# A change to a kernel

A Trainium2 kernel in Tile for eight cores. Each change is traced through the code before it is run; then its result is given, and at the end why.

## The inputs

From the reference program:

~~~python
D_MODEL = 1024
BATCH = 1
SEQ = 512
DEPTH = 2
DEC_BATCH = 1
DEC_SEQ = 256
PAST_LEN = 128
N_META = 16
BLOCK = 128
WINDOW = 128
N_HEADS = 8
N_KV_HEADS = 2
GQA_GROUP = N_HEADS // N_KV_HEADS
HEAD_DIM = 64
Q_DIM = N_HEADS * HEAD_DIM
KV_DIM = N_KV_HEADS * HEAD_DIM
POOL_DIM = D_MODEL // 2
POOL_WINDOWS = (2, 4, 8, 16)
N_POOL_GROUPS = len(POOL_WINDOWS)
POOL_GROUP = POOL_DIM // N_POOL_GROUPS
IN_DIM = Q_DIM + 2 * KV_DIM + POOL_DIM
MIX_DIM = Q_DIM + POOL_DIM
N_FOURIER_GROUPS = 4
FOURIER_GROUP = D_MODEL // N_FOURIER_GROUPS
D_FF = 2816
N_EVEN = (DEPTH + 1) // 2
N_ODD = DEPTH // 2
EPS = 1e-6
NEG_INF = -1e30
kernel_name = "hybrid_bidir_swa_pool_fnet_encoder"
_drawn_inputs = setup_float32
def setup_float32(seed: int = 0) -> dict:
    key = jax.random.key(0)
    ks = jax.random.split(key, 20)
    f32 = jnp.float32
    def nrm(k, shape, scale):
        return jax.random.normal(k, shape, f32) * scale
    def gain(k, shape):
        return 1.0 + 0.02 * jax.random.normal(k, shape, f32)
    return {
        "x_prompt": nrm(ks[0], (BATCH, SEQ, D_MODEL), 1.0),
        "x_sample": nrm(ks[1], (DEC_BATCH, DEC_SEQ, D_MODEL), 1.0),
        "meta_tokens": nrm(ks[2], (N_META, D_MODEL), 1.0),
        "norm_ffn1": gain(ks[3], (DEPTH, D_MODEL)),
        "ffn1_w_gate": nrm(ks[4], (DEPTH, D_MODEL, D_FF), D_MODEL ** -0.5),
        "ffn1_w_up": nrm(ks[5], (DEPTH, D_MODEL, D_FF), D_MODEL ** -0.5),
        "ffn1_w_down": nrm(ks[6], (DEPTH, D_FF, D_MODEL), D_FF ** -0.5),
        "norm_mix": gain(ks[7], (DEPTH, D_MODEL)),
        "w_in_ap": nrm(ks[8], (N_EVEN, D_MODEL, IN_DIM), D_MODEL ** -0.5),
        "attn_sink": nrm(ks[9], (N_EVEN, N_HEADS), 0.5),
        "pool_w": nrm(ks[10], (N_EVEN, N_POOL_GROUPS, POOL_GROUP, POOL_GROUP), POOL_GROUP ** -0.5),
        "pool_scale": gain(ks[11], (N_EVEN, POOL_DIM)),
        "w_out_ap": nrm(ks[12], (N_EVEN, MIX_DIM, D_MODEL), MIX_DIM ** -0.5),
        "w_out_fourier": nrm(ks[13], (N_ODD, D_MODEL, D_MODEL), D_MODEL ** -0.5),
        "norm_ffn2": gain(ks[14], (DEPTH, D_MODEL)),
        "ffn2_w_gate": nrm(ks[15], (DEPTH, D_MODEL, D_FF), D_MODEL ** -0.5),
        "ffn2_w_up": nrm(ks[16], (DEPTH, D_MODEL, D_FF), D_MODEL ** -0.5),
        "ffn2_w_down": nrm(ks[17], (DEPTH, D_FF, D_MODEL), D_FF ** -0.5),
        "norm_final": gain(ks[18], (D_MODEL,)),
    }
def setup_float32(seed=0):
    import zlib
    import numpy as np
    out = dict(_drawn_inputs(seed))
    spreads = {}
    factors = {'norm_ffn1': 5.222,
     'norm_mix': 3.657,
     'attn_sink': 60.352,
     'pool_scale': 5.024,
     'norm_ffn2': 6.078,
     'norm_final': 8.391}
    for name, (base, spread) in spreads.items():
        noise = np.random.default_rng([zlib.crc32(name.encode()), seed]).standard_normal(out[name].shape)
        drawn = base * np.exp(spread * noise) if base else spread * noise
        out[name] = __import__('jax').numpy.asarray(drawn.astype(out[name].dtype))
    for name, factor in factors.items():
        out[name] = (out[name] * factor).astype(out[name].dtype)
    return out
def setup_inputs():
    return {k: jnp.asarray(v).astype(jnp.bfloat16) for k, v in setup_float32(0).items()}
~~~

## The kernel

This version passes the check below. Parts that the changes do not touch are left out, as marked.

~~~python
import math
import ml_dtypes
import numpy as np
import concourse.bass as bass
import concourse.tile as tile
from concourse import mybir
BF = mybir.dt.bfloat16
F32 = mybir.dt.float32
I32 = mybir.dt.int32
AF = mybir.ActivationFunctionType
ALU = mybir.AluOpType
ALL = ("core_a", "core_b", "hbm")
GROUPS = [list(range(8))]
EPS = 1e-6
D = 1024
FF = 352
MT = [(0, 128), (128, 128), (256, 96)]
CH = [
    dict(name="P1", seq=0, pos=0, T=256, tiles=[(0, 128), (128, 128)]),
    dict(name="P2", seq=0, pos=256, T=272, tiles=[(0, 128), (128, 128), (256, 16)]),
    dict(name="S", seq=1, pos=0, T=272, tiles=[(0, 128), (128, 128), (256, 16)]),
]
SEQS = [528, 272]
SEQ_TILES = [[(128 * i, min(128, L - 128 * i)) for i in range((L + 127) // 128)] for L in SEQS]
# ... lines 25 to 40 left out
def _bf(a):
    return np.ascontiguousarray(np.asarray(a, dtype=np.float64).astype(np.float32).astype(ml_dtypes.bfloat16))
def _dft(n, rows, cols, scale, fn):
    k = (np.outer(rows, cols) % n).astype(np.float64)
    return fn(2 * np.pi * k / n) * scale
def _consts():
# ... lines 47 to 52 left out
    c["slopes"] = np.ascontiguousarray(np.tile((2.0 ** -(np.arange(8) + 1.0))[:, None, None], (1, 128, 1)).astype(np.float32))
# ... lines 54 to 72 left out
    pb = np.zeros((8, 128, nt, 144))
    for r in range(8):
        w = (2, 4, 8, 16)[r // 2]
        j = 0
        for s, L in enumerate(SEQS):
            B = np.zeros((L, L))
# ... lines 79 to 90 left out
def kernel(tc, ins, outs):
    nc = tc.nc
    cst = {k: nc.inline_tensor(v, name="kc_" + k) for k, v in _consts().items()}
    pools = []
    def pool(name, bufs, psum=False):
        cm = tc.psum_pool(name=name, bufs=bufs) if psum else tc.sbuf_pool(name=name, bufs=bufs)
        pools.append(cm)
        return cm.__enter__()
    P = pool("persist", 1)
    X = pool("xload", 3)
    W = pool("work", 3)
    W2 = pool("work2", 2)
    PG = pool("pg", 2, True)
    PD = pool("pd", 3, True)
    PM = pool("pm", 1, True)
    def dma(out, in_, eng=None):
        return (eng or nc.sync).dma_start(out=out, in_=in_)
    def load(name, shape, dt, src, eng=None, tag=None):
        t = P.tile(shape, dt, name=name, tag=tag, bufs=3) if tag else P.tile(shape, dt, name=name)
        dma(t[:], src, eng)
        return t
    def x_rows(ch, off, n):
        src = ins["x_sample"]
        a = ch["pos"] + off
        parts = []
        if a < 16:
            parts.append((0, 16 - a, ins["meta_tokens"][a:16, :]))
            parts.append((16 - a, n - (16 - a), src[0, 0 : a + n - 16, :]))
        else:
            parts.append((0, n, src[0, a - 16 : a - 16 + n, :]))
        return parts
    xt = {}
    def load_x(ci):
        for ti, (o, n) in enumerate(CH[ci]["tiles"]):
            t = X.tile([128, D], BF, name="xt", tag="xt", bufs=6)
            for p0, pn, src in x_rows(CH[ci], o, n):
                dma(t[p0 : p0 + pn, :], src)
            xt[ci, ti] = t
    wg, wu, wd = {}, {}, {}
    def load_w(f, l, which):
        k = (f, l)
        if which == "g":
            wg[k] = load("wg%d%d" % k, [128, 8, FF], BF, ins["ffn%d_w_gate" % f][l].rearrange("(k p) f -> p k f", p=128), tag="wg")
        elif which == "u":
            wu[k] = load("wu%d%d" % k, [128, 8, FF], BF, ins["ffn%d_w_up" % f][l].rearrange("(k p) f -> p k f", p=128), tag="wu")
        else:
            t = P.tile([128, 3, D], BF, name="wd%d%d" % k, tag="wd", bufs=3)
            src = ins["ffn%d_w_down" % f][l]
            dma(t[:, 0:2, :], src[0:256, :].rearrange("(k p) f -> p k f", p=128))
            dma(t[0:96, 2, :], src[256:352, :])
            wd[k] = t
    ident = P.tile([128, 128], BF, name="ident")
    grow = P.tile([8, 128], BF, name="grow")
    growb = P.tile([9, 128], BF, name="growb")
    gcol = P.tile([128, 17], F32, name="gcol")
    grow1 = P.tile([1, 128], BF, name="grow1")
    gcol1 = P.tile([128, 1], F32, name="gcol1")
    tiny = P.tile([1, 2], F32, name="tiny")
# ... lines 149 to 156 left out
    xs = [P.tile([128, 3, 128], BF, name="xs%d" % i) for i in range(2)]
    gcol0 = P.tile([128, 9], F32, name="gcol0")
# ... lines 159 to 171 left out
    zeros = P.tile([128, 512], BF, name="zeros")
    nc.vector.memset(zeros[:], 0.0)
    ones = P.tile([128, 1], BF, name="ones")
    nc.vector.memset(ones[:], 1.0)
    hb = [P.tile([128, 8, c["T"] + 4], BF, name="hb" + c["name"]) for c in CH]
    own = [P.tile([128, c["T"] + 4], BF, name="own" + c["name"]) for c in CH]
    send = [P.tile([128, 8, c["T"]], BF, name="send" + c["name"]) for c in CH]
    recv = [P.tile([128, 8, c["T"]], BF, name="recv" + c["name"]) for c in CH]
    h = [P.tile([128, c["T"]], F32, name="h" + c["name"]) for c in CH]
    rbc = [None] * 3
    rtok = [None] * 3
    bg = []
    owner = []
    vt = [P.tile([128, 3], F32, name="v" + c["name"]) for c in CH]
    def drip(n=1):
        for _ in range(min(n, len(bg))):
            bg.pop(0)()
    def flush():
        drip(len(bg))
        del owner[:]
    def merge(old):
        new = bg[:]
        del bg[:]
        while old or new:
            if old:
                bg.append(old.pop(0))
            if new:
                bg.append(new.pop(0))
    def rsqrt_steps(v, outs_):
        d = {}
        def t(k, dt=F32):
            d[k] = W2.tile([128, 3], dt, name="n" + k, tag="n" + k)
            return d[k]
        def f1():
            nc.vector.tensor_single_scalar(t("s", I32)[:], v[:].bitcast(I32), 1, op=ALU.logical_shift_right)
        def f2():
            nc.vector.tensor_scalar(t("y")[:].bitcast(I32), d["s"][:], -1.0, float(0x5F3759DF), op0=ALU.mult, op1=ALU.add)
        def f3():
            nc.vector.tensor_tensor(t("a")[:], d["y"][:], d["y"][:], op=ALU.mult)
        def f4():
            nc.vector.tensor_tensor(t("b")[:], d["a"][:], v[:], op=ALU.mult)
        def f5():
            nc.vector.tensor_scalar(t("c")[:], d["b"][:], 0.375, -1.25, op0=ALU.mult, op1=ALU.add)
        def f6():
            nc.vector.tensor_tensor(t("d")[:], d["c"][:], d["b"][:], op=ALU.mult)
        def f7():
            for o in outs_:
                nc.vector.scalar_tensor_tensor(o[:], in0=d["d"][:], scalar=1.875, in1=d["y"][:], op0=ALU.add, op1=ALU.mult)
        return [f1, f2, f3, f4, f5, f6, f7]
    def finish_stats(ci):
        owner.append(ci)
        r = W.tile([128, 3], F32, name="rt", tag="rt%d" % ci, bufs=2)
        rh = W.tile([128, 3], BF, name="rh", tag="rh%d" % ci, bufs=2)
        rtok[ci] = (r, rh)
        bg.extend(rsqrt_steps(vt[ci], [rh, r]))
    def seed_stats(ci, src):
        bg.append(lambda: nc.vector.tensor_scalar(vt[ci][:], src[:], 1.0 / D, EPS, op0=ALU.mult, op1=ALU.add))
    def prep_gains():
        ps = PM.tile([128, 16], F32, name="psg0", tag="pm")
        nc.tensor.matmul(ps[:, :8], grow[:], ident[:8, :8], start=True, stop=True)
        nc.vector.tensor_copy(gcol0[:, :8], ps[:, :8])
    def prep_gain0():
        ps = PG.tile([128, 512], F32, name="psg2", tag="g")
        nc.tensor.matmul(ps[:, 0:1], grow[:], ident[:8, bass.ds(pid_p, 1)], start=True, stop=True)
        nc.vector.tensor_copy(gcol0[:, 8:9], ps[:, 0:1])
    def prep_gains2():
        ps = PM.tile([128, 16], BF, name="psg1", tag="pm")
        nc.tensor.transpose(ps[:, :9], growb[:], ident[:9, :9])
        nc.vector.tensor_copy(gcol[:, 8:17], ps[:, :9])
    sst = [P.tile([128, 3], F32, name="ss" + c["name"]) for c in CH]
    for t in sst:
        nc.vector.memset(t[:], 0.0)
    def pro_square(ci, ti):
        n = CH[ci]["tiles"][ti][1]
        x = xt[ci, ti]
        junk = W2.tile([128, D], BF, name="junk", tag="junk")
        if ti == 0:
            nc.vector.tensor_tensor_reduce(junk[:n, :], x[:n, :], x[:n, :], 1.0, 0.0, ALU.mult, ALU.add, sst[ci][:n, ti : ti + 1])
        else:
            nc.scalar.activation(junk[:n, :], x[:n, :], AF.Square, accum_out=sst[ci][:n, ti : ti + 1])
    def pro_stats(ci):
        seed_stats(ci, sst[ci])
        finish_stats(ci)
    def pro_transpose(ci, ti):
        o, n = CH[ci]["tiles"][ti]
        x = xt[ci, ti]
        ps = PD.tile([128, 8, 128], BF, name="pst", tag="pd")
        ps2 = PG.tile([128, 8, 128], BF, name="pst2", tag="u") if ti == 1 else ps
        for k in range(8):
            nc.tensor.transpose((ps if k < 4 else ps2)[:, k, :n], x[:n, 128 * k : 128 * k + 128], ident[:n, :n])
        return ps, ps2
    def pro_evac(ci, ti, ps, k0=0, k1=8):
        o, n = CH[ci]["tiles"][ti]
        if k0 > 0 or k1 == 8:
            nc.vector.tensor_tensor(hb[ci][:, k0:k1, o : o + n], ps[:, k0:k1, :n], gcol0[:, k0:k1].unsqueeze(2).broadcast_to([128, k1 - k0, n]), op=ALU.mult)
            drip()
        else:
            for k in range(k0, k1):
                nc.scalar.activation(hb[ci][:, k, o : o + n], ps[:, k, :n], AF.Copy, scale=gcol0[:, k : k + 1])
    def pro_all(ci):
        nt = len(CH[ci]["tiles"])
        pss = [pro_transpose(ci, t) for t in range(nt)]
        pro_evac(ci, 1, pss[1][0], 0, 4)
        pro_evac(ci, 0, pss[0][0])
        if nt == 3:
            pro_evac(ci, 2, pss[2][0])
        pro_evac(ci, 1, pss[1][1], 4, 8)
    def pro_resid(ci):
        ch = CH[ci]
        ps2 = PM.tile([128, 512], BF, name="pst2", tag="pm") if ci == 2 else PD.tile([128, 512], BF, name="pst2", tag="pd")
        for ti, (o, n) in enumerate(ch["tiles"]):
            src = xt[ci, ti][:n, bass.ds(pid_p * 128, 128)] if ci == 2 else xs[ci][:n, ti, :]
            nc.tensor.transpose(ps2[:, o : o + n], src, ident[:n, :n])
        nc.scalar.copy(h[ci][:], ps2[:, : ch["T"]])
    def exchange_rs(ci):
        with tc.collective(replica_groups=GROUPS, shared_outs=[recv[ci][:]], sems=1, stream="c%d" % ci) as cc:
            inc = cc.remote_dma_broadcast_einops(recv[ci][:], send[ci][:], remote_sem=cc.sems[0], rearrange="R p S f -> S p R f")
            cc.wait_inc(cc.sems[0], inc, acquire=[recv[ci][:]])
    def exchange_ag(ci):
        with tc.collective(replica_groups=GROUPS, shared_outs=[hb[ci][:]], sems=1, stream="c%d" % ci) as cc:
            inc = cc.remote_dma_broadcast_einops(hb[ci][:], own[ci][:], remote_sem=cc.sems[0], repeat="R p f -> S p R f")
            cc.wait_inc(cc.sems[0], inc, acquire=[hb[ci][:]])
    relieve = [False]
    def publish1(ci, gain):
        T = CH[ci]["T"]
        sq = W.tile([128, 272], BF, name="sq", tag="sq")
        nc.scalar.activation(sq[:, :T], h[ci][:], AF.Square)
        if relieve[0]:
            nc.scalar.activation(own[ci][:, :T], h[ci][:], AF.Copy, scale=gain)
        else:
            nc.vector.tensor_scalar(own[ci][:, :T], h[ci][:], gain, None, op0=ALU.mult)
        return sq
    def token_sums(tl, sq, dst):
        ps = PM.tile([128, 4], F32, name="pss", tag="pm")
        nt = len(tl)
        n0 = tl[0][1]
        full = sum(1 for _, n in tl if n == n0)
        for i, (o, n) in enumerate(tl):
            nc.tensor.matmul(ps[:n, i : i + 1], sq[:, o : o + n], ones[:], start=True, stop=True)
        cp = nc.vector.tensor_copy
        cp(dst[:n0, 0:full], ps[:n0, :full])
        if full < nt:
            n = tl[-1][1]
            cp(dst[:n, full:nt], ps[:n, full:nt])
    def publish2(ci, sq, mirrored=False):
        T = CH[ci]["T"]
        if mirrored:
            tl = CH[ci]["tiles"]
            nt = len(tl)
            ps = PM.tile([128, 512], F32, name="pmir", tag="pm") if ci == 2 else PD.tile([128, 512], F32, name="pmir", tag="pd")
# ... lines 322 to 330 left out
            token_sums(CH[ci]["tiles"], sq, own[ci][:, T : T + 4])
        exchange_ag(ci)
    def norm_stats(ci, mix=False):
        T = CH[ci]["T"]
        old = []
        if mix:
            old = bg[:]
            del bg[:]
        else:
            flush()
        sv = W.tile([128, 3], F32, name="nsv", tag="nsv%d" % ci, bufs=2)
        bg.append(lambda: nc.vector.tensor_reduce(sv[:], hb[ci][:, :, T : T + 3].rearrange("p r t -> p t r"), axis=mybir.AxisListType.X, op=ALU.add))
        seed_stats(ci, sv)
        finish_stats(ci)
        merge(old)
    def norm_bc(ci):
        ch = CH[ci]
        if ci in owner:
            flush()
        rh = rtok[ci][1]
        pb = PM.tile([128, 512], F32, name="prb", tag="pm")
        for i, (o, n) in enumerate(ch["tiles"]):
            nc.tensor.matmul(pb[:, o : o + n], rh[:n, i : i + 1].broadcast_to([n, 128]), ident[:n, :n], start=True, stop=True)
        b = W.tile([128, 272], F32, name="rb", tag="rb%d" % ci, bufs=1)
        nc.scalar.copy(b[:, : ch["T"]], pb[:, : ch["T"]])
        rbc[ci] = b
    scl = [0.5] * 3
    def ffn(ci, f, l, tags={}, late=False, gfirst=False, hooks={}, dve_evac=(2, 5), tanh=False):
        scl[ci] = 0.25 if tanh else 0.5
        T = CH[ci]["T"]
        key = (f, l)
        act = W2.tile([128, 3, 272], BF, name="act", tag="act")
        pgs, pus, pds, tg = {}, {}, {}, {}
        def hook(n):
            for fn in hooks.get(n, ()):
                fn()
        def gate(mi):
            m0, mn = MT[mi]
            pgs[mi] = pg = PG.tile([128, 512], F32, name="psg", tag="g")
            for k in range(8):
                if mi == 2 and k == 7:
                    hook("h2")
                nc.tensor.matmul(pg[:mn, :T], wg[key][:, k, m0 : m0 + mn], hb[ci][:, k, :T], start=k == 0, stop=k == 7)
        def up(mi):
            m0, mn = MT[mi]
            pus[mi] = pu = PG.tile([128, 512], F32, name="psu", tag="u")
            for k in range(8):
                nc.tensor.matmul(pu[:mn, :T], wu[key][:, k, m0 : m0 + mn], hb[ci][:, k, :T], start=k == 0, stop=k == 7)
        sg = {}
        def et(mi):
            m0, mn = MT[mi]
            sg[mi] = s = W.tile([128, 272], F32, name="sg", tag="sg")
            t = W.tile([128, 272], F32, name="tg", tag="tg")
            nc.vector.tensor_tensor(t[:mn, :T], pgs[mi][:mn, :T], rbc[ci][:mn, :T], op=ALU.mult)
            drip()
            if tanh:
                tg[mi] = t
                nc.scalar.activation(s[:mn, :T], t[:mn, :T], AF.Tanh, scale=0.5)
            else:
                nc.scalar.activation(s[:mn, :T], t[:mn, :T], AF.Silu)
        def eu(mi):
            m0, mn = MT[mi]
            if tanh:
                u = W.tile([128, 272], F32, name="sg2", tag="sg2")
                nc.vector.scalar_tensor_tensor(u[:mn, :T], in0=sg[mi][:mn, :T], scalar=1.0, in1=tg[mi][:mn, :T], op0=ALU.add, op1=ALU.mult)
                drip()
                sg[mi] = u
            nc.vector.tensor_tensor(act[:mn, mi, :T], pus[mi][:mn, :T], sg[mi][:mn, :T], op=ALU.mult)
            drip()
        def down(m, k0, k1):
            if k0 == 0:
                if m in tags:
                    pds[m] = PG.tile([128, 512], F32, name="psd", tag=tags[m])
                elif m < 3 or m > 4:
                    pds[m] = PD.tile([128, 512], F32, name="psd", tag="pd")
                else:
                    pds[m] = PG.tile([128, 512], F32, name="psd", tag="gu"[m - 3])
            for ki in range(k0, k1):
                kn = MT[ki][1]
                nc.tensor.matmul(pds[m][:, :T], wd[key][:kn, ki, 128 * m : 128 * m + 128], act[:kn, ki, :T], start=ki == 0, stop=ki == 2)
        def evac(m):
            if m in dve_evac:
                nc.vector.tensor_copy(send[ci][:, m, :], pds[m][:, :T])
                drip()
            else:
                nc.scalar.copy(send[ci][:, m, :], pds[m][:, :T])
# ... lines 417 to 463 left out
    def reduce_a(ci):
        T = CH[ci]["T"]
        a = W2.tile([128, 4, 272], BF, name="ra", tag="ra", bufs=1)
        nc.vector.tensor_tensor(a[:, :, :T], recv[ci][:, 0:4, :], recv[ci][:, 4:8, :], op=ALU.add)
        drip()
        b = W2.tile([128, 2, 272], BF, name="rb2", tag="rb2", bufs=1)
        nc.vector.tensor_tensor(b[:, :, :T], a[:, 0:2, :T], a[:, 2:4, :T], op=ALU.add)
        drip()
        half[ci] = b
    def reduce_steps(ci):
        T = CH[ci]["T"]
        st = {}
        def s0():
            st["a"] = a = W2.tile([128, 4, 272], BF, name="ra", tag="ra", bufs=1)
            nc.vector.tensor_tensor(a[:, :, :T], recv[ci][:, 0:4, :], recv[ci][:, 4:8, :], op=ALU.add)
            drip()
        def s1():
            st["b"] = b = W2.tile([128, 2, 272], BF, name="rb2", tag="rb2", bufs=1)
            nc.vector.tensor_tensor(b[:, :, :T], st["a"][:, 0:2, :T], st["a"][:, 2:4, :T], op=ALU.add)
            drip()
        def s2():
            st["c"] = c = W2.tile([128, 272], F32, name="rc", tag="rc", bufs=1)
            nc.vector.tensor_tensor(c[:, :T], st["b"][:, 0, :T], st["b"][:, 1, :T], op=ALU.add)
            drip()
        def s3():
            st["d"] = d = W2.tile([128, 272], F32, name="rd", tag="rd", bufs=1)
            nc.vector.scalar_tensor_tensor(d[:, :T], in0=st["c"][:, :T], scalar=scl[ci], in1=rbc[ci][:, :T], op0=ALU.mult, op1=ALU.mult)
            drip()
        def s4():
            nc.vector.tensor_tensor(h[ci][:], h[ci][:], st["d"][:, :T], op=ALU.add)
            drip()
        return s0, s1, s2, s3, s4
    def reduce_b(ci, kind):
        T = CH[ci]["T"]
        b = half[ci]
        c = W2.tile([128, 272], F32, name="rc", tag="rc", bufs=1)
        nc.vector.tensor_tensor(c[:, :T], b[:, 0, :T], b[:, 1, :T], op=ALU.add)
        drip()
        if kind == "ffn":
            d = W2.tile([128, 272], F32, name="rd", tag="rd", bufs=1)
# ... lines 504 to 510 left out
    w_in = P.tile([128, 8, 256], BF, name="w_in")
    w_o = P.tile([128, 8, 128], BF, name="w_o")
    w_pg = P.tile([128, 4, 128], BF, name="w_pg")
    wpl = P.tile([128, 4, 128], BF, name="wpl")
    wplT = P.tile([128, 4, 128], BF, name="wplT")
    negd = P.tile([128, 384], BF, name="negd")
    bias = P.tile([128, 384], F32, name="abias")
    slp1 = P.tile([128, 1], F32, name="slp1")
    sinkb = P.tile([128, 1], BF, name="sinkb")
    sink = P.tile([128, 1], F32, name="sink")
    poolb = P.tile([128, 8, 144], BF, name="poolb")
    sbufs = [P.tile([128, 385], F32, name="s_%d" % i) for i in range(3)]
    def load_in():
        wi = ins["w_in_ap"][0]
        offs = [pid_s * 64, (pid_s // 4) * 64 + 512, (pid_s // 4) * 64 + 640, pid_s * 64 + 768]
        for q in range(4):
            dma(w_in[:, :, 64 * q : 64 * q + 64], wi[:, bass.ds(offs[q], 64)].rearrange("(k p) f -> p k f", p=128))
    def load_mixer():
        gate_tile(w_o)
        wo = ins["w_out_ap"][0]
        dma(w_o[0:64, :, :], wo[0:512, :].rearrange("(r p) f -> p r f", p=64))
        dma(w_pg[:], wo[512:1024, :].rearrange("(g p) f -> p g f", p=128))
        dma(wpl[:], ins["pool_w"][0].rearrange("g c d -> c g d"))
        dma(negd[:], cst["pdist"][:, :])
        dma(slp1[:], cst["slopes"][bass.ds(pid_s, 1), :, :].rearrange("o p q -> (o p) q"))
        dma(grow1[:], ins["norm_ffn1"][1:2, bass.ds(pid_s * 128, 128)])
        dma(sinkb[:], ins["attn_sink"][0:1, 0:1].broadcast_to([128, 1]))
        dma(poolb[:], cst["poolb"][bass.ds(pid_s, 1), :, :, :].rearrange("o p t q -> (o p) t q"))
    def prep_mixer():
        pt = PG.tile([128, 5, 128], BF, name="wplT", tag="g")
        for g in range(4):
            nc.tensor.transpose(pt[:, g, :], wpl[:, g, :], ident[:])
        nc.tensor.transpose(pt[:, 4, 0:1], grow1[:], ident[:1, :1])
        for g in range(4):
            nc.scalar.activation(wplT[:, g, :], pt[:, g, :], AF.Copy, scale=gcol[:, G_PS + g : G_PS + g + 1])
        nc.scalar.copy(gcol1[:], pt[:, 4, 0:1])
    def prep_mixer1():
        nc.vector.tensor_scalar(bias[:], negd[:], slp1[:], None, op0=ALU.mult)
        nc.vector.tensor_scalar(sink[:], sinkb[:], -1.0, None, op0=ALU.mult)
        for s in sbufs:
            nc.vector.tensor_copy(s[:, 384:385], sink[:])
    def prep_mixer2():
        for hf in range(2):
            pw = PD.tile([128, 4, 128], F32, name="pwc", tag="pd")
            for q in range(4):
                r = 4 * hf + q
                nc.tensor.matmul(pw[64:128, q, :], wplT[:, r // 2, 64 * (r % 2) : 64 * (r % 2) + 64], w_pg[:, r // 2, :], start=True, stop=True)
            nc.scalar.copy(w_o[64:128, 4 * hf : 4 * hf + 4, :], pw[64:128])
    qT = [P.tile([64, L], BF, name="qT%d" % s) for s, L in enumerate(SEQS)]
    kT = [P.tile([64, L], BF, name="kT%d" % s) for s, L in enumerate(SEQS)]
    vu = [[P.tile([128, 128], BF, name="vu%d_%d" % (s, i)) for i in range(len(SEQ_TILES[s]))] for s in range(2)]
    mixT = [P.tile([128, c["T"]], BF, name="mixT" + c["name"]) for c in CH]
    def in_proj(ci):
        ch = CH[ci]
        T, s, pos = ch["T"], ch["seq"], ch["pos"]
        st = {}
        def qk():
            st["pq"] = pq = PD.tile([128, 512], F32, name="pqk", tag="pd")
            for k in range(8):
                nc.tensor.matmul(pq[:, :T], w_in[:, k, 0:128], hb[ci][:, k, :T], start=k == 0, stop=k == 7)
        def v(i, tag="pd"):
            o, n = ch["tiles"][i]
            st["v", i] = pv = (PD if tag == "pd" else PG).tile([128, 512], F32, name="pvu", tag=tag)
            for k in range(8):
                nc.tensor.matmul(pv[:n, :128], hb[ci][:, k, o : o + n], w_in[:, k, 128:256], start=k == 0, stop=k == 7)
        def ve(i):
            o, n = ch["tiles"][i]
            nc.scalar.activation(vu[s][(pos + o) // 128][:n, :], st["v", i][:n, :128], AF.Copy, scale=rtok[ci][0][:n, i : i + 1])
        def qke():
            pq = st["pq"]
            nc.vector.scalar_tensor_tensor(qT[s][:, pos : pos + T], in0=pq[0:64, :T], scalar=-0.125, in1=rbc[ci][0:64, :T], op0=ALU.mult, op1=ALU.mult)
            drip()
            nc.vector.tensor_tensor(kT[s][:, pos : pos + T], pq[64:128, :T], rbc[ci][64:128, :T], op=ALU.mult)
            drip()
        return qk, v, ve, qke
    class Attn:
        def __init__(self, s, i):
            self.s, self.i = s, i
            L = SEQS[s]
            self.q0, self.qn = SEQ_TILES[s][i]
            self.k0, self.k1 = max(0, self.q0 - 128), min(L, self.q0 + 256)
            self.kn = self.k1 - self.k0
            self.lo = 384 - self.kn
            self.kts = [j for j in range(len(SEQ_TILES[s])) if self.k0 <= SEQ_TILES[s][j][0] < self.k1]
        def score_pe(self, tag="pd"):
            s, qn = self.s, self.qn
            self.ps = (PD if tag == "pd" else PG).tile([128, 512], F32, name="pqk2", tag=tag)
            nc.tensor.matmul(self.ps[:qn, : self.kn], qT[s][:, self.q0 : self.q0 + qn], kT[s][:, self.k0 : self.k1], start=True, stop=True)
        def score(self, sb):
            qn, lo = self.qn, self.lo
            c0 = self.k0 - (self.q0 - 128)
            m = W.tile([128, 1], F32, name="am", tag="am")
            nc.vector.tensor_tensor_reduce(sb[:qn, lo:384], self.ps[:qn, : self.kn], bias[:qn, c0 : c0 + self.kn], 1.0, sink[:qn, :], ALU.add, ALU.min, m[:qn, :])
            drip()
            self.pe = W.tile([128, 385], BF, name="ape", tag="ape")
            self.den = W.tile([128, 1], F32, name="aden", tag="aden")
            nc.scalar.activation(self.pe[:qn, lo:385], sb[:qn, lo:385], AF.Exp, bias=m[:qn, :], scale=-1.0, accum_out=self.den[:qn, :])
        def normalize(self):
            qn, lo = self.qn, self.lo
            rec = W.tile([128, 1], F32, name="arec", tag="arec")
            nc.vector.reciprocal(rec[:qn, :], self.den[:qn, :])
            drip()
            self.pn = W.tile([128, 384], BF, name="apn", tag="apn")
            nc.vector.tensor_scalar(self.pn[:qn, lo:384], self.pe[:qn, lo:384], rec[:qn, :], None, op0=ALU.mult)
            drip()
        def flip(self, tag="pm"):
            s, qn = self.s, self.qn
            pt = {"pm": PM, "pd": PD}.get(tag, PG).tile([128, 3, 128], BF, name="apt", tag=tag)
            self.pT = W.tile([128, 3, 128], BF, name="apT", tag="apT")
# ... lines 620 to 624 left out
            if nf:
                nc.scalar.copy(self.pT[:, :nf, :qn], pt[:, :nf, :qn])
            if nf < len(self.kts):
                kk = SEQ_TILES[s][self.kts[-1]][1]
                nc.scalar.copy(self.pT[:kk, nf, :qn], pt[:kk, nf, :qn])
        def mix(self, tag="u"):
            s, i, qn, q0 = self.s, self.i, self.qn, self.q0
            self.po = po = (PD if tag == "pd" else PG).tile([128, 512], F32, name="apo", tag=tag)
# ... lines 633 to 636 left out
            if i + 1 < len(SEQ_TILES[s]):
                srcs.append((i + 1, 0, qn - 8, 8))
            for a, (j, b0, o0, w) in enumerate(srcs):
                kk = SEQ_TILES[s][j][1]
                nc.tensor.matmul(po[64:128, o0 : o0 + w], vu[s][j][:kk, 64:128], poolb[:kk, base + j, b0 : b0 + w], start=a == 0, stop=a == len(srcs) - 1)
            for a, j in enumerate(self.kts):
                kk = SEQ_TILES[s][j][1]
                nc.tensor.matmul(po[0:64, :qn], vu[s][j][:kk, 0:64], self.pT[:kk, a, :qn], start=a == 0, stop=a == len(self.kts) - 1)
        def put(self):
            ci = 2 if self.s else (0 if self.i < 2 else 1)
            q0 = self.q0 - CH[ci]["pos"]
            nc.scalar.copy(mixT[ci][:, q0 : q0 + self.qn], self.po[:, : self.qn])
    def mix_ag(ci):
        with tc.collective(replica_groups=GROUPS, shared_outs=[recv[ci][:]], sems=1, stream="c%d" % ci) as cc:
            inc = cc.remote_dma_broadcast_einops(recv[ci][:], mixT[ci][:], remote_sem=cc.sems[0], repeat="R p f -> S p R f")
            cc.wait_inc(cc.sems[0], inc, acquire=[recv[ci][:]])
    def out_proj(ci, tag="pd"):
        T = CH[ci]["T"]
        pf = (PD if tag == "pd" else PG).tile([128, 512], F32, name="pso", tag=tag)
        for r in range(8):
            nc.tensor.matmul(pf[:, :T], w_o[:, r, :], recv[ci][:, r, :], start=r == 0, stop=r == 7)
        nc.vector.tensor_tensor(h[ci][:], h[ci][:], pf[:, :T], op=ALU.add)
        drip()
    wf = P.tile([128, 8, 128], BF, name="wf")
    dftf = P.tile([128, 544], BF, name="dftf")
    perm = P.tile([128, 128], BF, name="perm")
    wx = P.tile([4, 128], BF, name="wx")
    wx1 = P.tile([1, 4, 128], BF, name="wx1")
    gx = [P.tile([4, c["T"]], BF, name="gx" + c["name"]) for c in CH]
    esum = P.tile([128, 4, 272], BF, name="esum")
    dftl = [P.tile([128, len(SEQ_TILES[s]), 2, L], BF, name="dftl%d" % s) for s, L in enumerate(SEQS)]
    wcs = P.tile([128, 4, 256], BF, name="wcs")
    ftok = [[P.tile([128, 256], BF, name="ft%d_%d" % (s, i)) for i in range(len(SEQ_TILES[s]))] for s in range(2)]
    def gate_tile(t):
        v = t[:].rearrange("p a b -> p (a b)") if len(t.shape) == 3 else t[:].rearrange("p a b c -> p (a b c)")
        nc.vector.memset(v[0:1, 0:1], 0.0)
    def load_wf():
        gate_tile(wf)
        nc.vector.memset(dftf[0:1, 0:1], 0.0)
        nc.vector.memset(perm[0:1, 0:1], 0.0)
        dma(wf[:], ins["w_out_fourier"][0].rearrange("(k p) f -> p k f", p=128))
        dma(dftf[:], cst["dftf"][:, :])
        dma(perm[:], cst["perm"][bass.ds(pid_s, 1), :, :].rearrange("o p q -> (o p) q"))
    def load_dft(s):
        gate_tile(dftl[s])
        dma(dftl[s][:], cst["dftl%d" % s][:, :, :, :])
    def prep_fourier(cs):
        wv = wf[:].rearrange("p (g k) f -> p g k f", k=2)
        dv = dftf[:, 0:512].rearrange("p (c k m) -> p c k m", c=2, k=2)
        pw = PD.tile([128, 4, 128], F32, name="pwf", tag="pd")
        for k in range(2):
            nc.tensor.matmul(pw[:], dv[:, cs, k, :], wv[:, :, k, :], start=k == 0, stop=k == 1)
        nc.scalar.copy(wcs[:, :, 128 * cs : 128 * cs + 128], pw[:])
    def prep_mid():
        wv = wf[:].rearrange("p (g k) f -> p g k f", k=2)
        dv = dftf[:, 512:544].rearrange("p (k g c) -> p k g c", k=2, g=4)
        pw = PD.tile([128, 512], F32, name="pwx", tag="pd")
        for g in range(4):
            for k in range(2):
                nc.tensor.matmul(pw[:4, :128], dv[:, k, g, :], wv[:, g, k, :], start=g == 0 and k == 0, stop=g == 3 and k == 1)
        nc.scalar.copy(wx[:], pw[:4, :128])
        for g in range(4):
            dma(wx1[:, g, :], wx[g : g + 1, :])
    def fold(ci):
        T = CH[ci]["T"]
        hv = hb[ci][:].rearrange("p (g b) t -> p g b t", b=2)
        if ci > 0:
            dma(gx[ci][:], hv[0:1, :, 1, :T])
        nc.vector.tensor_tensor(esum[:, :, :T], hv[:, :, 0, :T], hv[:, :, 1, :T], op=ALU.add)
        drip()
    def fold_odd(ci):
        T = CH[ci]["T"]
        hv = hb[ci][:].rearrange("p (g b) t -> p g b t", b=2)
        nc.vector.tensor_tensor(hv[:, :, 0, :T], hv[:, :, 0, :T], hv[:, :, 1, :T], op=ALU.subtract)
        drip()
    def fourier1(ci):
        ch = CH[ci]
        s, pos = ch["seq"], ch["pos"]
        flush()
        for i, (o, n) in enumerate(ch["tiles"]):
            pf = PG.tile([128, 512], F32, name="pf1", tag="g" if i % 2 else "u")
            for g in range(4):
                nc.tensor.matmul(pf[:n, :128], esum[:, g, o : o + n], wcs[:, g, :128], start=g == 0, stop=False)
            if ci == 0:
                for g in range(4):
                    nc.tensor.matmul(pf[:n, :128], hb[ci][0:1, 2 * g + 1, o : o + n], wx1[:, g, :], start=False, stop=g == 3)
            else:
                nc.tensor.matmul(pf[:n, :128], gx[ci][:, o : o + n], wx[:], start=False, stop=True)
            for g in range(4):
                nc.tensor.matmul(pf[:n, 128:256], hb[ci][:, 2 * g, o : o + n], wcs[:, g, 128:256], start=g == 0, stop=g == 3)
            nc.scalar.activation(ftok[s][(pos + o) // 128][:n, :], pf[:n, :256], AF.Copy, scale=rtok[ci][0][:n, i : i + 1])
    def fourier2(ci):
        part = fourier2_parts(ci, "pd")
        part(range(len(SEQ_TILES[CH[ci]["seq"]])), True)
    def fourier2_parts(ci, tag):
        ch = CH[ci]
        T, s, pos = ch["T"], ch["seq"], ch["pos"]
        st = {"first": True}
        def go(tiles, last):
            tiles = list(tiles)
            if st["first"]:
                st["pf"] = (PM if tag == "pm" else PD).tile([128, 512], F32, name="pf2", tag=tag)
            pf = st["pf"]
            for i in tiles:
                n = SEQ_TILES[s][i][1]
                for cs in range(2):
                    nc.tensor.matmul(pf[:, :T], ftok[s][i][:n, 128 * cs : 128 * cs + 128], dftl[s][:n, i, cs, pos : pos + T], start=st["first"], stop=last and i == tiles[-1] and cs == 1)
                    st["first"] = False
            if last:
                nc.vector.tensor_tensor(h[ci][:], h[ci][:], pf[:, :T], op=ALU.add)
        return go
    fins = [[(16, 128), (144, 112)], [(0, 91), (91, 91), (182, 90)], [(16, 128), (144, 128)]]
    finw = [260, 388, 276]
    fin = [P.tile([128, w], BF, name="fin%d" % i) for i, w in enumerate(finw)]
    finall = [hb[0], P.tile([128, 8, finw[1]], BF, name="fina1"), hb[2]]
    def fin_init():
        for ci in range(3):
            nc.gpsimd.memset(fin[ci][:], 0.0)
    def fin_pub(ci, sq):
        tl = fins[ci]
        nt = len(tl)
        pt = PD.tile([128, 512], BF, name="pft", tag="pd")
        for i, (o, n) in enumerate(tl):
            nc.tensor.transpose(pt[:n, 128 * i : 128 * i + 128], own[ci][:, o : o + n], ident[:])
        n0 = tl[0][1]
        full = sum(1 for _, n in tl if n == n0)
        nc.scalar.copy(fin[ci][:n0, : 128 * full], pt[:n0, : 128 * full])
        if full < nt:
            n = tl[-1][1]
            nc.scalar.copy(fin[ci][:n, 128 * full : 128 * nt], pt[:n, 128 * full : 128 * nt])
        token_sums(tl, sq, fin[ci][:, 128 * nt : 128 * nt + 4])
        with tc.collective(replica_groups=GROUPS, shared_outs=[finall[ci][:n0]], sems=1, stream="c%d" % ci) as cc:
            inc = cc.remote_dma_broadcast_einops(finall[ci][:n0], fin[ci][:n0], remote_sem=cc.sems[0], repeat="R p f -> S p R f")
            cc.wait_inc(cc.sems[0], inc, acquire=[finall[ci][:n0]])
    identf = P.tile([128, 128], F32, name="identf")
    gfin = P.tile([128, 128], BF, name="gfin")
    facc = P.tile([128, 2], F32, name="facc")
    def fin_init2():
        nc.vector.memset(facc[:], 0.0)
        nc.vector.memset(epst[:], EPS)
        nc.vector.memset(gfin[0:1, 0:1], 0.0)
        dma(gfin[:], ins["norm_final"][:].rearrange("(o p) -> o p", o=1).broadcast_to([128, 128]))
        nc.scalar.copy(identf[:], ident[:])
    epst = P.tile([128, 1], F32, name="epst")
    halves = [fins[0][0], fins[0][1]]
    FW = 130
    def flat(t, a, n, w):
        return t[:].rearrange("p a b -> p (a b)")[:, a : a + n * w].rearrange("p (a b) -> p a b", a=n)
    hs = [flat(send[0], 0, 8, 128), flat(send[0], 1024, 8, 112)]
    hr = [flat(recv[0], 0, 8, 128), flat(recv[0], 1024, 8, 112)]
    hf = [fin[0][:, 0:FW], fin[0][:, FW : 2 * FW]]
    ha = [flat(hb[0], 0, 8, FW), flat(hb[0], 8 * FW, 8, FW)]
    ptl = {}
    def ffn_last(f, l, hooks):
        ci = 0
        T = CH[ci]["T"]
        c0 = halves[0][0]
        key = (f, l)
        act = W2.tile([128, 3, 272], BF, name="act", tag="act")
        pgs, pus, sg = {}, {}, {}
        def hook(n):
            for fn in hooks.get(n, ()):
                fn()
        def proj(w, mi, tag, d):
            m0, mn = MT[mi]
            d[mi] = p = PG.tile([128, 512], F32, name="psl", tag=tag)
            for k in range(8):
                nc.tensor.matmul(p[:mn, c0:T], w[key][:, k, m0 : m0 + mn], hb[ci][:, k, c0:T], start=k == 0, stop=k == 7)
        def et(mi):
            mn = MT[mi][1]
            s = W.tile([128, 272], F32, name="sg", tag="sg")
            t = W.tile([128, 272], F32, name="tg", tag="tg")
            nc.vector.tensor_tensor(t[:mn, c0:T], pgs[mi][:mn, c0:T], rbc[ci][:mn, c0:T], op=ALU.mult)
            drip()
            nc.scalar.activation(s[:mn, c0:T], t[:mn, c0:T], AF.Silu)
            sg[mi] = s
        def es(mi):
            mn = MT[mi][1]
            u = W.tile([128, 272], F32, name="sg2", tag="sg2")
            nc.vector.scalar_tensor_tensor(u[:mn, c0:T], in0=sg[mi][:mn, c0:T], scalar=0.5, in1=rbc[ci][:mn, c0:T], op0=ALU.mult, op1=ALU.mult)
            drip()
            sg[mi] = u
        def eu(mi):
            mn = MT[mi][1]
            nc.vector.tensor_tensor(act[:mn, mi, c0:T], pus[mi][:mn, c0:T], sg[mi][:mn, c0:T], op=ALU.mult)
            drip()
        def down(p, q, a, k0, k1):
            o, n = halves[a]
            for j in range(4):
                m = 4 * q + j
                for ki in range(k0, k1):
                    kn = MT[ki][1]
                    nc.tensor.matmul(p[:, j, :n], wd[key][:kn, ki, 128 * m : 128 * m + 128], act[:kn, ki, o : o + n], start=ki == 0 and j == 0, stop=ki == 2 and j == 3)
        def evac(p, q, a):
            n = halves[a][1]
            (nc.vector.tensor_copy if q else nc.scalar.copy)(hs[a][:, 4 * q : 4 * q + 4, :], p[:, :, :n])
# ... lines 833 to 856 left out
        pd = {(0, q): PD.tile([128, 4, 128], F32, name="pdl", tag="pd") for q in range(2)}
# ... lines 858 to 860 left out
        for a in range(2):
            if a:
                pd[1, 0] = PD.tile([128, 4, 128], F32, name="pdl", tag="pd")
                pd[1, 1] = PG.tile([128, 4, 128], F32, name="pdl", tag="g")
# ... lines 865 to 871 left out
        for a in range(2):
            o, n = halves[a]
            ptl[a] = PG.tile([128, 512], F32, name="ptl", tag="u")
            nc.tensor.matmul(ptl[a][:n, :128], h[0][:, o : o + n], identf[:], start=True, stop=False)
    def fin_half(a):
        o, n = halves[a]
        pt = ptl[a]
        for r in range(8):
            nc.tensor.matmul(pt[:n, :128], hr[a][:, r, :], ident[:], start=False, stop=r == 7)
        j = W2.tile([128, D], BF, name="junk", tag="junk")
        nc.scalar.activation(j[:n, :128], pt[:n, :128], AF.Square, accum_out=facc[:n, a : a + 1])
        nc.vector.tensor_tensor(hf[a][:n, 0:128], pt[:n, :128], gfin[:n, :], op=ALU.mult)
        nc.vector.tensor_copy(hf[a][:, 128:129], facc[:, a : a + 1])
        with tc.collective(replica_groups=GROUPS, shared_outs=[ha[a]], sems=1, stream="f%d" % a) as cc:
            inc = cc.remote_dma_broadcast_einops(ha[a], hf[a], remote_sem=cc.sems[0], repeat="R p f -> S p R f")
            cc.wait_inc(cc.sems[0], inc, acquire=[ha[a]])
    def out_halves():
        tl = [[W.tile([128, 1], F32, name="hv%d" % q, tag="hv%d%d" % (q, a), bufs=1) for q in range(4)] for a in range(2)]
# ... lines 890 to 894 left out
        for a in range(2):
            o, n = halves[a]
            r = tl[a][3]
            ot = X.tile([128, D], BF, name="ot", tag="xt", bufs=6)
# ... lines 899 to 903 left out
    def fin_stats(ci, last=False):
        nt = len(fins[ci])
        n0 = fins[ci][0][1]
        r = W.tile([128, 3], F32, name="rf", tag="rf%d" % ci, bufs=1)
        sv = W.tile([128, 3], F32, name="fsv", tag="fsv%d" % ci, bufs=1)
        rtok[ci] = (r, None)
        flush()
        part = finall[ci][:n0, :, 128 * nt : 128 * nt + nt]
        bg.append(lambda: nc.vector.tensor_reduce(sv[:n0, :nt], part.rearrange("p r t -> p t r"), axis=mybir.AxisListType.X, op=ALU.add))
        if last:
            rt = W.tile([128, 3], F32, name="frt", tag="frt%d" % ci, bufs=1)
# ... lines 915 to 919 left out
    def fin_out(ci, engs, only=None):
        flush()
        for i, (o, n) in enumerate(fins[ci]):
            if only is not None and i != only:
                continue
            ot = X.tile([128, D], BF, name="ot", tag="xt", bufs=6)
# ... lines 926 to 937 left out
    def pub(ci, kind, gain):
        st = {}
        def b():
            reduce_b(ci, "ffn" if kind in ("fin", "four") else kind)
        def c():
            st["sq"] = publish1(ci, gain)
        def d():
            publish2(ci, st["sq"], kind == "four")
        def e():
            fin_pub(ci, st["sq"])
        return (lambda: reduce_a(ci)), b, c, (e if kind == "fin" else d)
    def col(i):
        return gcol[:, i : i + 1]
    def later(f, l, q):
        def go():
# ... lines 953 to 955 left out
            tile_ = P.tile([128, w, D if q == "d" else FF], BF, name="%s%d%d" % (t, f, l), tag=t, bufs=3)
# ... lines 957 to 967 left out
    def steady(prev, kind, gain, nxt, load=(), extra={}):
        hk = {}
        if prev is not None:
            a, b, c, d = pub(prev, kind, gain)
            hk = {"u1": [a] + list(load), "g2": [b], "m2": [c], "d1": [d]}
        if nxt is not None:
            hk["u0"] = [lambda: norm_stats(nxt)]
        for k, v in extra.items():
            hk[k] = hk.get(k, []) + v
        return hk
    def table(fn):
        nc.scalar.activation(tiny[:, 1:2], tiny[:, 0:1], fn)
    def warm(n):
        ps = PM.tile([128, 512], F32, name="pwarm", tag="pm")
        for _ in range(n):
            nc.tensor.matmul(ps[:], zeros[:, 0:128], zeros[:], start=True, stop=True)
    A = [Attn(0, i) for i in range(5)] + [Attn(1, i) for i in range(3)]
    turn = {t: k for k, t in enumerate((5, 6, 7, 4, 3, 2, 1, 0))}
    def seq(*fns):
        def go():
            for f in fns:
                f()
        return go
    def S(t):
        return lambda: A[t].score(sbufs[turn[t] % 3])
    def K(t, tag="pd"):
        return lambda: A[t].score_pe(tag)
    def Z(t):
        return lambda: A[t].normalize()
    def F(t, tag="pm"):
        return lambda: A[t].flip(tag)
    def N(t):
        return seq(A[t].normalize, A[t].flip)
    def hot(n):
        def go():
            for _ in range(n):
                ps = PD.tile([128, 512], F32, name="phot", tag="pd")
                nc.tensor.matmul(ps[:], zeros[:, 0:128], zeros[:], start=True, stop=True)
        return go
    def M(t, tag="u"):
        return lambda: A[t].mix(tag)
    def U(t):
        return lambda: A[t].put()
    def NS(ci):
        return lambda: norm_stats(ci)
    def NB(ci):
        return lambda: norm_bc(ci)
    def MA(ci):
        return lambda: mix_ag(ci)
    def mixed(ci, first, gain):
        st = {}
        def c():
            st["sq"] = publish1(ci, gain)
        return (lambda: first(ci)), c, (lambda: publish2(ci, st["sq"]))
    def early(prev, kind, gain, extra={}, last="g2"):
        a, b, c, d = pub(prev, kind, gain)
        hk = {"u0": [a], "m0": [b], "u1": [c], last: [d]}
        for k, v in extra.items():
            hk[k] = hk.get(k, []) + v
        return hk
    def run():
# ... lines 1029 to 1040 left out
        p = [mixed(ci, pro_resid, gcol0[:, 8:9]) for ci in range(2)]
        ffn(2, 1, 0, late=True, gfirst=True, hooks={
            "m0": [p[1][0]], "u1": [p[1][1]], "g2": [p[0][0]], "m2": [p[1][2], p[0][1]],
            "d0": [p[0][2], load_mixer], "d3": [lambda: pro_resid(2)],
            "d4": [NS(1)], "d5": [lambda: drip(2)], "d6": [lambda: drip(2)], "d7": [lambda: drip(2)]}, dve_evac=(1, 4, 6))
        a, b, c, d = pub(2, "ffn", col(G_MIX[0]))
        r0, r1, r2, r3, r4 = reduce_steps(2)
        ffn(1, 1, 0, tags={5: "g", 6: "u"}, late=True, hooks={
            "g0": [flush, prep_gains2],
            "u0": [r0], "m0": [r1], "u1": [NS(0), r2], "m1": [r3], "g2": [r4],
            "m2": [c, prep_mixer], "d0": [d], "end": [lambda: table(AF.Exp)],
            "d1": [prep_mixer1], "d2": [lambda: norm_stats(2, mix=True)], "d3": [lambda: drip(2)], "d4": [lambda: drip(2)], "d5": [lambda: drip(2)],
            "d6": [lambda: drip(2)], "d7": [lambda: drip(4)]})
        fin_init()
        ip = [in_proj(c) for c in range(3)]
# ... lines 1056 to 1058 left out
        vs = [f for i in range(3) for f in (lambda i=i: v(i, "g" if i == 2 else "pd"), lambda i=i: ve(i))]
        relieve[0] = True
        ffn(0, 1, 0, tanh=True, dve_evac=(1, 4, 6), hooks={
            "g0": [prep_mixer2, qk, load_wf, later(2, 0, "g"), later(2, 0, "u"), later(2, 0, "d")], "u0": [a, NB(2), qke, vs[0], vs[1]], "m0": [b, vs[2], vs[3], vs[4], vs[5], K(5), S(5), K(6)],
            "u1": [S(6), c, K(7)], "m1": [Z(5), S(7)], "g2": [d, Z(6), Z(7)], "m2": [F(5, "g"), F(6), F(7, "pd")], "n1": [M(5), U(5)], "n2": [M(6), U(6)], "n3": [M(7, "g"), U(7), MA(2)],
            "d2": [NS(1), drip],
            "d3": [lambda: drip(2)], "d4": [lambda: drip(2)], "d5": [lambda: drip(2)], "d6": [lambda: drip(2)], "d7": [lambda: drip(2)]})
        a, b, c, d = pub(0, "ffn", col(G_MIX[0]))
        qk1, v1, ve1, qke1 = ip[1]
        qk0, v0, ve0, qke0 = ip[0]
        vs0 = [f for i in range(2) for f in (lambda i=i: v0(i), lambda i=i: ve0(i))]
        relieve[0] = False
        out_proj(2)
        oc[2]()
# ... lines 1073 to 1088 left out
        c()
        ffn(2, 2, 0, late=True, tanh=True, dve_evac=(0, 1, 2, 5), hooks={
            "g0": [S(4), S(3)], "p1": [d, Z(4), Z(3)], "p2": [F(4, "pd")],
            "u0": [NS(0), lambda: drip(4), later(1, 1, "g"), later(1, 1, "u")],
            "u1": [M(4, "pd"), qk0, lambda: drip(2), lambda: v0(0, "g"), lambda: v0(1, "u"), NB(0), U(4), lambda: ve0(0), qke0, lambda: ve0(1)],
            "m1": [F(3, "pd")], "h2": [K(2), S(2), K(1), S(1)],
            "g2": [M(3, "pd"), U(3), K(0), Z(2), S(0)], "m2": [F(2), Z(1)], "n0": [Z(0)], "n2": [M(2, "g"), U(2), MA(1)],
            "n4": [F(1)], "d0": [F(0, "u")], "d2": [M(1, "pd"), U(1)], "d4": [M(0, "pd"), U(0), MA(0), lambda: out_proj(1, "g"), oc[1]], "d7": [od[1]]})
        prep_fourier(1)
        table(AF.Silu)
# ... lines 1099 to 1102 left out
        a, b, c, d = pub(2, "ffn", gcol1[:])
        r0, r1, r2, r3, r4 = reduce_steps(2)
        ffn(1, 2, 0, late=True, hooks={
            "g0": [od[0], lambda: drip(9)], "p1": [r0, r1], "u0": [r2, later(1, 1, "d"), later(2, 1, "g")], "u1": [r3], "m1": [NS(0)], "g2": [r4], "m2": [c], "d1": [d]})
        ffn(0, 2, 0, tags={5: "g", 6: "u"}, hooks=steady(1, "ffn", gcol1[:], 2, extra={"g0": [lambda: load_dft(1), lambda: load_dft(0)]}))
        ffn(2, 1, 1, tags={5: "g", 6: "u"}, hooks=steady(0, "ffn", gcol1[:], 1, load=[later(2, 1, "u")]))
        ffn(1, 1, 1, tags={5: "g", 6: "u"}, hooks=steady(2, "four", col(G_MIX[1]), 0, load=[later(2, 1, "d")]))
        f2, fc, fd = zip(*[mixed(c, fourier2, col(G_F2[1])) for c in range(3)])
        a, b, c, d = pub(1, "four", col(G_MIX[1]))
        r0, r1, r2, r3, r4 = reduce_steps(1)
        ffn(0, 1, 1, tags={7: "g"}, hooks={
            "g0": [NS(2)], "u0": [lambda: fold(2), lambda: fold_odd(2)], "u1": [r0], "m1": [r1, lambda: fourier1(2), r2, r3, r4, c],
            "g2": [d], "m2": [f2[2], fc[2]], "d0": [lambda: fold(1)], "d1": [fd[2], NS(1)], "d6": [lambda: fold_odd(1)]})
        fourier1(1)
        norm_stats(2)
        flush()
        a, b, c, d = pub(0, "four", col(G_MIX[1]))
        halfp2 = fourier2_parts(1, "pm")
        ffn(2, 2, 1, tags={5: "g", 6: "u"}, late=True, dve_evac=(0, 1, 3, 5), hooks={
            "g0": [a, b, c, fin_init2], "p2": [d], "m1": [NS(0), drip, lambda: fold(0), lambda: fold_odd(0)], "g2": [lambda: drip(2)], "m2": [flush], "n2": [lambda: fourier1(0)],
            "d0": [lambda: halfp2((2, 3, 4), False)], "d3": [lambda: halfp2((0, 1), True), fc[1]], "d6": [fd[1]]})
        f2[0]()
        fc[0]()
        norm_stats(1)
        hot(2)()
        a, b, c, d = pub(2, "fin", col(G_FIN))
        r0, r1, r2, r3, r4 = reduce_steps(2)
        ffn(1, 2, 1, tags={5: "g", 6: "u"}, late=True, hooks={"g0": [fd[0]], "p1": [flush], "p2": [r0, r1], "u0": [r2], "u1": [r3], "m1": [NS(0)], "g2": [r4], "m2": [c], "d3": [d]})
        r0, r1, r2, r3, r4 = reduce_steps(1)
        a, b, c, e = pub(1, "fin", col(G_FIN))
        ffn_last(2, 1, {
            "g0": [lambda: fin_stats(2), drip], "x0": [lambda: drip(2)],
            "u1": [r0], "e2": [r1], "m2": [lambda: fin_out(2, "aa", 0), r2, r3], "d0": [r4, c], "d1": [e, lambda: table(AF.Sqrt)]})
        hot(2)()
        fin_half(0)
        fin_out(2, "vv", 1)
        fin_half(1)
        fin_stats(1, last=True)
        fin_out(1, "vva")
        out_halves()
    ET = mybir.EngineType
# ... lines 1144 to 1148 left out
~~~

## The check

Each version is built for the chip and then run in the instruction-level simulator with its race detector on. The run must end, and the outputs must be finite and agree with the reference within bounds. A version can fail by a data race, a semaphore race, a deadlock, NaN or inf, wrong values, a read of memory that it has not written, or a refusal by the build. The simulator fills memory that was never written with NaN and refuses most reads of bytes that still belong to an earlier tile. Tile gives a tile its slot at its first write; tiles of one tag take their slots in the order in which the code first writes them, while other ready work may be reordered; a deadlock over slots is found when the kernel is built. The race detector takes semaphore waits and drains, with what follows from them, as order. Queue order serves between TensorE's matmuls and transposes, except in the row-tile case below; on another engine it does not order a compute instruction's write after an earlier compute instruction's read, whatever the distance. It also counts as data races, when nothing orders them, two engines on one PSUM bank and 32-partition quadrant, reads included; two matmuls from different row tiles of one tiling mode into one bank and quadrant; and two Pool instructions in which different Q7 cores both read or both write the same 16 partitions, the cores being counted from each operand's start partition. A wait on an engine's compute instruction covers its earlier compute instructions. Most reads of SBUF or PSUM bytes last written under another tensor's name are refused, padding included.

## Change 1, to the kernel above

~~~diff
--- before.py
+++ after.py
@@ -725,6 +725,29 @@
             for g in range(4):
                 nc.tensor.matmul(pf[:n, 128:256], hb[ci][:, 2 * g, o : o + n], wcs[:, g, 128:256], start=g == 0, stop=g == 3)
             nc.scalar.activation(ftok[s][(pos + o) // 128][:n, :], pf[:n, :256], AF.Copy, scale=rtok[ci][0][:n, i : i + 1])
+    fa = {}
+    def f1a(ci):
+        T = CH[ci]["T"]
+        pa = PG.tile([128, 512], F32, name="pfa", tag="u")
+        pb = PG.tile([128, 512], F32, name="pfb", tag="g")
+        fa[ci] = t = W2.tile([128, 2, 272], BF, name="fa", tag="fa", bufs=1)
+        for g in range(4):
+            nc.tensor.matmul(pa[:, :T], wcs[:, g, 0:128], esum[:, g, :T], start=g == 0, stop=False)
+        nc.tensor.matmul(pa[:, :T], wx[:], gx[ci][:, :T], start=False, stop=True)
+        nc.scalar.copy(t[:, 0, :T], pa[:, :T])
+        for g in range(4):
+            nc.tensor.matmul(pb[:, :T], wcs[:, g, 128:256], hb[ci][:, 2 * g, :T], start=g == 0, stop=g == 3)
+        nc.vector.tensor_copy(t[:, 1, :T], pb[:, :T])
+    def f1b(ci, eng="aaa"):
+        ch = CH[ci]
+        s, pos = ch["seq"], ch["pos"]
+        flush()
+        pf = PD.tile([128, 3, 256], BF, name="pfb2", tag="pd")
+        for c in range(2):
+            for i, (o, n) in enumerate(ch["tiles"]):
+                nc.tensor.transpose(pf[:n, i, 128 * c : 128 * c + 128], fa[ci][:, c, o : o + n], ident[:])
+        for i, (o, n) in enumerate(ch["tiles"]):
+            nc.scalar.activation(ftok[s][(pos + o) // 128][:n, :], pf[:n, i, :], AF.Copy, scale=rtok[ci][0][:n, i : i + 1])
     def fourier2(ci):
         part = fourier2_parts(ci, "pd")
         part(range(len(SEQ_TILES[CH[ci]["seq"]])), True)
@@ -1111,15 +1134,15 @@
         a, b, c, d = pub(1, "four", col(G_MIX[1]))
         r0, r1, r2, r3, r4 = reduce_steps(1)
         ffn(0, 1, 1, tags={7: "g"}, hooks={
-            "g0": [NS(2)], "u0": [lambda: fold(2), lambda: fold_odd(2)], "u1": [r0], "m1": [r1, lambda: fourier1(2), r2, r3, r4, c],
-            "g2": [d], "m2": [f2[2], fc[2]], "d0": [lambda: fold(1)], "d1": [fd[2], NS(1)], "d6": [lambda: fold_odd(1)]})
-        fourier1(1)
+            "g0": [NS(2)], "u0": [lambda: fold(2), lambda: fold_odd(2)], "u1": [r0], "m1": [r1, lambda: f1a(2), r2, r3, r4, c],
+            "g2": [d], "m2": [lambda: f1b(2)], "n2": [f2[2], fc[2]], "d0": [lambda: fold(1)], "d2": [fd[2], NS(1)], "d6": [lambda: fold_odd(1)]})
+        f1a(1)
         norm_stats(2)
         flush()
         a, b, c, d = pub(0, "four", col(G_MIX[1]))
         halfp2 = fourier2_parts(1, "pm")
         ffn(2, 2, 1, tags={5: "g", 6: "u"}, late=True, dve_evac=(0, 1, 3, 5), hooks={
-            "g0": [a, b, c, fin_init2], "p2": [d], "m1": [NS(0), drip, lambda: fold(0), lambda: fold_odd(0)], "g2": [lambda: drip(2)], "m2": [flush], "n2": [lambda: fourier1(0)],
+            "g0": [lambda: f1b(1), a, b, c, fin_init2], "p2": [d], "m1": [NS(0), drip, lambda: fold(0), lambda: fold_odd(0)], "g2": [lambda: drip(2)], "m2": [flush], "n2": [lambda: fourier1(0)],
             "d0": [lambda: halfp2((2, 3, 4), False)], "d3": [lambda: halfp2((0, 1), True), fc[1]], "d6": [fd[1]]})
         f2[0]()
         fc[0]()
~~~

### Trace

1. The diff by hunk.
   - Hunk 1 adds `f1a`: PSUM tiles `pfa` (tag "u") and `pfb` (tag "g"), and an SBUF tile `fa` (`W2`, `bufs=1`, [128, 2, 272] bf16). It reads `wcs`, `esum`, `wx`, `gx` and `hb`.
   - Hunk 1 also adds `f1b`: a `flush()`, a bf16 PSUM tile `pfb2` (tag "pd"), transposes of `fa`, and scaled copies into `ftok`.
   - Hunk 2, in `ffn(0, 1, 1)`: `fourier1(2)` becomes `f1a(2)` at "m1" and `f1b(2)` at "m2". `f2[2], fc[2]` move from "m2" to "n2", and `fd[2], NS(1)` from "d1" to "d2".
   - `fourier1(1)` becomes `f1a(1)`, with `f1b(1)` first in "g0" of `ffn(2, 2, 1)`. `fourier1(0)` stays.

2. Arithmetic of `f1a`. A matmul gives lhsT.T @ rhs. The old form put `esum[:, g, o:o+n]` stationary and `wcs[:, g, :128]` moving, giving [n, 128]. The new form swaps them, giving [128, T], the transpose of the same sum.
   - The mid term `wx[:]` ([4, 128]) against `gx[ci][:, :T]` ([4, T]) contracts the same 4 rows.
   - The sine half swaps `hb[ci][:, 2 * g]` and `wcs[:, g, 128:256]` likewise.
   - `f1b` transposes column o+j of `fa` to partition j of slot i, at columns 0:128 for c=0 and 128:256 for c=1. That is `ftok`'s old layout.
   - The token scale `rtok[ci][0][:n, i : i + 1]` comes after, on token partitions. The values agree, with one added bf16 rounding, small against the bf16 roundings already on this path.

3. Is every operand legal? With T=272, `pfa` and `pfb` use 272 fp32 columns, 1088 of a 2048-byte bank. `pfb2` is 3·256·2 = 1536 bytes, one bank.
   - The transposes take bf16 `fa[ci][:, c, o : o + n]` with K=128 and `ident[:]` [128, 128]. The output is bf16, matching the input, as the Trainium skill's PSUM page requires for transposes.
   - Each transpose writes 128 unit-step columns from a 256-byte multiple, so every 4-byte pair is aligned. ScalarE and VectorE only read PSUM here; GpSimd is absent.
   - For i=2, n=16, only 16 partitions are written and only `pf[:16, 2, :]` is read. Legal, and no byte is read unwritten.

4. Accumulation flags. `pfa` opens with `start=g == 0`, runs four K=128 matmuls, then the K=4 one with `stop=True`. All start at partition 0 and cover the same 128 output partitions and T columns, so one `first_mm` clears all four quadrants and the rest add. `pfb` has its own tile and so its own bank.
   - Could K=4 after K=128 be two row tiles of one tiling mode? Both start at row 0, so no second row tile at another start position appears.
   - In `pfb2` nothing accumulates, and transposes overwrite even though each clears the bank's bits. That closes it.

5. Sources for ci=2. `fold(2)` at "u0" writes `gx[2]` by DMA and `esum`; `fold_odd(2)` then overwrites the even blocks. `f1a(2)` at "m1" reads all three afterwards. `fold(1)` rewrites `esum` at "d0", after `f1a(2)` in the code, so Tile records the write after read. `wcs` and `wx` are the same tiles the replaced `fourier1` read.
   - For ci=1, `fold(1)` at "d0" and `fold_odd(1)` at "d6" precede `f1a(1)`. `fold(0)` comes at "m1" of the next layer, after it. Both calls have ci above 0, so `gx[ci]` is written in each.

6. Does dropping `flush()` from `f1a` leave `rtok` unready? `f1a` does not read `rtok`. `NS(2)` at "g0" queues the statistics and `f1b(2)` flushes before its scaled copies are coded. `NS(1)` at "d2" is followed by `norm_stats(2)`, which flushes, and `f1b(1)` flushes again. In both, writer precedes reader in code.

7. The single `fa` slot. `f1a(2)` writes both halves 0:272, `f1b(2)` reads them, then `f1a(1)` takes the slot. Releasing it needs only the "m2" transposes. `f1b(1)` reads `fa[1]`, T=272 again. No crossing of tenants.

8. Slots of "u" and "g" at "m1". Each tag has two. `pfa` and `pfb` need `psu`/`psg` tiles released by `et`/`eu`, which do not depend on `f1a`. The old call used u, g, u there, so demand falls. `pfa` ends with the ScalarE copy and `pfb` with the VectorE copy. No cycle.

9. Tag "pd" has three slots. `pfb2` at "m2" is released by three ScalarE copies, which need `rtok[2]` from bg steps on VectorE. None depends on a later pd tile.
   - `pf2` at "n2" is the sharper question: `down` gives "pd" to m=0, 1, 2, and these may be open when `pf2` is wanted. The driver in `ffn` is partly left out, so the exact place of "n2" is not shown.
   - If `pf2` comes fourth, it waits for `pds[0]`, whose last matmul needs `act` chunk 2 and whose release needs `evac(0)`. Neither reads `pf2`, `h[2]` or `ftok`. Such ready work may run ahead of the waiting matmul, so the wait is one-way.
   - If `pf2` comes third, `pds[2]` waits for the add into `h[2]`, which needs only `ftok[1]` and `dftl[1]`. No cycle either way.

10. Hook order. "n2" is used in a late layer without tanh and in a non-late layer with tanh; its firing in a non-late layer without tanh sits in left-out lines. `fd[2]` at "d2" needs `st["sq"]` from `fc[2]`. `ffn(2, 2, 0)` places MA(1) in "n2" with M(1) work in "d2", which suits n before d, but this is not proved.

11. Collectives. `d` still issues stream c1 at "g2" and `fd[2]` stream c2 later. Their relative order and semaphores are unchanged. `exchange_ag(2)` overwrites `hb[2]` after `f1a(2)` has read it.

12. Space. `fa` adds 2·272·2 = 1088 bytes per partition. Printed tiles, with small ones padded to 32 bytes, add up thus:
    - xt 12288, weights 52224, hb/own/send/recv/h 43488, xs and zeros 2560, small constants 1472: 112032.
    - Mixer tiles 18624 and q/k/v/mixT 6848: 137504. Fourier tiles 28416 and final tiles 8960: 174880.
    - `W` about 23040 and `W2` 13184: 211104, hence 212192 with `fa`, against about 208 KiB.
    - The spare of about 600 bytes must also cover any tiles in left-out lines, so the total cannot be completed. The printed lines fit.

13. Weighing. No certain fault was found. The transposed product, flags, sources and release chains hold. The riskiest new access is the `f1b` transpose reading `fa`, closed by both halves being written over 0:T in `f1a` and by `flush()` before the scale is read. Remaining doubts are the thin SBUF margin and the unseen placement of "n2". The forecast is a pass.

Verdict before the run: it passes the check (chance of passing: 77 in 100).

### Result

The version deadlocked.

~~~text
concourse.bass_interp.DeadlockException: Deadlock detected!
Tile pf2_2362 (needed by I-2363, InstMatmult from kernel.py::766) is waiting for a slot of tag 'pd' of pool 'pd' (bufs=3); all of that tag's slots are held by psd_2353, psd_2356, psd_2359.
If the tiles on a line above must be live at the same time, raise bufs= for their tag or give some of them another tag.
Core 0, ins I-2364, InstMatmult from kernel.py::766 deadlocked waiting for instruction I-2363, InstMatmult from kernel.py::766 to start in instruction I-2364
Core 0, ins I-2365, InstMatmult from kernel.py::766 deadlocked waiting for instruction I-2364, InstMatmult from kernel.py::766 to start in instruction I-2365
Core 0, ins I-2369, InstTensorTensor from kernel.py::769 deadlocked waiting for instruction I-2368, InstMatmult from kernel.py::766 to complete in instruction I-2369
Core 0, ins I-2371, InstActivation from kernel.py::298 deadlocked waiting for instruction I-2369, InstTensorTensor from kernel.py::769 to complete in instruction I-2371
Core 0, ins I-2372, InstTensorScalarPtr from kernel.py::302 deadlocked waiting for instruction I-2369, InstTensorTensor from kernel.py::769 to complete in instruction I-2372
Core 0, ins I-2374, InstMatmult from kernel.py::410 deadlocked waiting for instruction I-2368, InstMatmult from kernel.py::766 to start in instruction I-2374
Core 0, ins I-2375, InstMatmult from kernel.py::410 deadlocked waiting for instruction I-2374
~~~

## Why change 1 failed

Another version passed the same check. Against the failing version:

~~~diff
--- before.py
+++ after.py
@@ -749,7 +749,7 @@
         for i, (o, n) in enumerate(ch["tiles"]):
             nc.scalar.activation(ftok[s][(pos + o) // 128][:n, :], pf[:n, i, :], AF.Copy, scale=rtok[ci][0][:n, i : i + 1])
     def fourier2(ci):
-        part = fourier2_parts(ci, "pd")
+        part = fourier2_parts(ci, "pm" if ci == 2 else "pd")
         part(range(len(SEQ_TILES[CH[ci]["seq"]])), True)
     def fourier2_parts(ci, tag):
         ch = CH[ci]
~~~

The message gives the holders: `pf2` needs a slot of tag `pd` (`bufs=3`), and three `psd` tiles hold all of them. In `down`, m = 0, 1 and 2 take `PD` tiles (`m < 3 or m > 4`). Change 1 moved `f2[2]` from "m2" to "n2", and the instruction ids put `psd_2353`, `psd_2356` and `psd_2359` before `pf2_2362`.

At that point the three tiles lack their last chunk: `down` works in pieces `k0` to `k1`, with `stop=ki == 2`, and the numbers 2353 to 2361 leave room for only two matmuls after each tile. The message shows the ring: the matmul at `down`'s line, I-2374, waits for I-2368, the last `pf2` matmul, to start. That is TensorE program order. I-2374 likely opens the next `psd` tile, since the number 2373 before it is free for that tile. The matmuls that finish the three tiles also come after I-2368. `evac` cannot free a slot before those matmuls, and `pf2` cannot start before a slot is free. The rule, one tag's slots plus in-order matmuls, comes from the message and the code, whose `tc.manual_schedule` keeps TensorE's matmuls in written order.

Hunk 1 gives `pf2` for ci == 2 the tag `pm`, in another pool, so the ring is gone. This cures it. In the kernel before change 1, `f2[2]` stood at "m2", likely before these `down` tiles were opened.

On a chip. The build stops while the instructions are being ordered, so no program exists and nothing reaches a chip.

The trace in hindsight. Step 9 went wrong. It reached the right place, with `pf2` fourth in `pd`, and then closed it: "Such ready work may run ahead of the waiting matmul, so the wait is one-way." It looked only for data dependence and assumed that later `down` matmuls could overtake `pf2`'s. Both run on TensorE, whose written order `tc.manual_schedule` keeps in this kernel, and the message shows the `down` matmul waiting for `pf2`'s to start.

The printed `down` shows the danger: a tile is taken at `k0 == 0` and completed only at `ki == 2`, so three can stand open, and `bufs=3` is all there is. The sentence in step 13, "release chains hold", falls with it, and step 13 also named the wrong risk: the `f1b` transpose reading `fa` stays in the passing version.

Step 4 justifies the missing row-tile conflict by equal start rows alone; the passing version keeps these matmuls and shows no conflict there. Step 12's space doubt did not show: the build got as far as ordering, and the passing version keeps `fa`. Step 10's doubt about "n2" is answered too: the hook fires, after three `psd` tiles.

To carry over. When a hook that takes a PSUM tile moves in among split accumulations, count the tag's slots held by unfinished groups. If all are held, check whether the matmuls that finish those groups come later on TensorE than the new tile's matmuls.
